# A change to a kernel

A Trainium2 kernel in raw Bass. Each change is traced through the code before it is run; then its result is given, and at the end why.

## The inputs

From the reference program:

~~~python
D_MODEL = 1024
BATCH = 1
SEQ = 1024
DEPTH = 1
SSM_GROUP = 16
SSM_GROUPS = 32
SSM_WIDTH = SSM_GROUP * SSM_GROUPS
SSM_STATE = 64
HEAD_DIM = 64
HEADS_PER_GROUP = 8
ATTN_PATTERNS = ((128, 1), (512, 4), (2048, 16))
N_ATTN_GROUPS = 3
ATTN_WIDTH = HEADS_PER_GROUP * HEAD_DIM
QKV_WIDTH = N_ATTN_GROUPS * ATTN_WIDTH
QBLK = 128
IN_WIDTH = SSM_WIDTH + 3 * QKV_WIDTH + 2 * D_MODEL
SPLIT_POINTS = (SSM_WIDTH, SSM_WIDTH + QKV_WIDTH, SSM_WIDTH + 2 * QKV_WIDTH,
                SSM_WIDTH + 3 * QKV_WIDTH, SSM_WIDTH + 3 * QKV_WIDTH + D_MODEL)
N_EXPERTS = 64
TOP_K = 8
N_EXPERT_GROUPS = 8
TOPK_GROUPS = 4
EXPERT_HIDDEN = 256
SHARED_HIDDEN = 256
ROUTED_SCALE = 2.5
DISPATCH_BLK = 128
LN_EPS = 1e-5
DEEPNORM_ALPHA = (2 * DEPTH) ** 0.25
DEEPNORM_BETA = (8 * DEPTH) ** -0.25
kernel_name = "s5_dilated_attn_gated_moe_deepnorm"
~~~

The reference program's inputs, by name, type and shape:

~~~text
x: float32 [1, 1024, 1024]
w_in: float32 [1, 1024, 7168]
b_in: float32 [1, 7168]
ssm_lam_re: float32 [1, 32, 64]
ssm_lam_im: float32 [1, 32, 64]
ssm_log_dt: float32 [1, 32]
ssm_b_re: float32 [1, 32, 64, 16]
ssm_b_im: float32 [1, 32, 64, 16]
ssm_c_re: float32 [1, 32, 16, 64]
ssm_c_im: float32 [1, 32, 16, 64]
ssm_d: float32 [1, 32, 16]
w_glu: float32 [1, 512, 512]
w_br_ssm: float32 [1, 512, 1024]
w_br_attn: float32 [1, 512, 1024]
w_out: float32 [1, 1024, 1024]
ln1_g: float32 [1, 1024]
ln1_b: float32 [1, 1024]
router_w: float32 [1, 1024, 64]
router_bias: float32 [1, 64]
exp_w_gate: float32 [1, 64, 1024, 256]
exp_w_up: float32 [1, 64, 1024, 256]
exp_w_down: float32 [1, 64, 256, 1024]
sh_w_gate: float32 [1, 1024, 256]
sh_w_up: float32 [1, 1024, 256]
sh_w_down: float32 [1, 256, 1024]
ln2_g: float32 [1, 1024]
ln2_b: float32 [1, 1024]
~~~

## The kernel

This version passes the check below. Parts that the changes do not touch are left out, as marked.

~~~python
from contextlib import ExitStack
import numpy as np
import concourse.bass as bass
from concourse import mybir
F32 = mybir.dt.float32
F32R = mybir.dt.float32r
BF16 = mybir.dt.bfloat16
FP16 = mybir.dt.float16
I32 = mybir.dt.int32
ALU = mybir.AluOpType
ACT = mybir.ActivationFunctionType
AX = mybir.AxisListType
P = 128
D = 1024
L = 1024
KD = D // P
NT = L // P
# ... lines 18 to 22 left out
NG, NH, DH = 3, 8, 64
HP = NH // 2
# ... lines 25 to 43 left out
        self.eng, self.sem, self.base, self.n = eng, sem, 0, 0
# ... lines 45 to 53 left out
        self.before, self.n, self.per_turn = self.base + self.n, 0, per_turn
# ... lines 55 to 61 left out
def mm3(eng, out, lh, ll, rh, rl, first, last):
    eng.matmul(out, lh, rh, start=first, stop=False, skip_group_check=True)
    eng.matmul(out, lh, rl, start=False, stop=False, skip_group_check=True)
    return eng.matmul(out, ll, rh, start=False, stop=last, skip_group_check=True)
# ... lines 66 to 77 left out
    def sem(self, name):
        self.sems.append(self.nc.alloc_semaphore(name))
        return self.sems[-1]
def constants(nc, m):
# ... lines 82 to 94 left out
    def write_masks(pool):
# ... lines 96 to 103 left out
        ch.do(pool.tensor_tensor(odd, odd, near, ALU.subtract))
# ... lines 105 to 157 left out
    for part in (6.28125, 1.9350051879882812e-3, 3.0199159819e-7):
# ... lines 159 to 173 left out
def s5_powers(pool, ch, t, pr, pi):
    pool.wait_ge(t["bar_ready"], 1)
    half = 1
    while half < T:
# ... lines 178 to 183 left out
        ch(pool.tensor_tensor(pr[:, :, new], wide[0], wide[1], ALU.subtract))
# ... lines 185 to 187 left out
class FirstWeights:
    RAW, WR, TURNS = 3, 2, NG * HP
    def __init__(self, m, io):
        self.raw = m.sb("w_raw_first", [P, 2048])
        self.hi, self.lo = m.sb("w_hi_first", [P, 1024], F32R), m.sb("w_lo_first", [P, 1024], F32R)
        self.v_raw = m.sb("v_w_raw", [P, self.RAW, 512])
        by_k = lambda t: t.rearrange("p (k n) -> p k n", k=KD)
        self.qk_raw, self.both = by_k(self.raw[:, 0:1024]), self.raw[:, 1024:2048].rearrange("p (a b) -> p a b", a=4)
        self.k_first = self.both.rearrange("p a (b c) -> p (a b) c", b=2)
        self.q_hi, self.q_lo = by_k(self.hi[:, :]), by_k(self.lo[:, :])
# ... lines 198 to 212 left out
    def split_hi(self, act):
        act.wait_ge(self.ld_qk, 16)
        act.activation(self.q_hi, self.qk_raw, ACT.Copy, scale=-LO).then_inc(self.hi_made, 1)
    def split_lo(self, dve):
        dve.wait_ge(self.hi_made, 1)
        dve.scalar_tensor_tensor(out=self.q_lo, in0=self.qk_raw, scalar=-LO, in1=self.q_hi.bitcast(F32),
                                 op0=ALU.mult, op1=ALU.subtract).then_inc(self.lo_made, 1)
def mixer_input(nc, m, cst, io, xT_hi, xT_lo, keep, scr, first):
    with ExitStack() as stack:
# ... lines 222 to 278 left out
        def split_hi(act, k):
# ... lines 280 to 282 left out
            act.activation(w_hi[:, k % WR, :], w_raw[:, k % RAW, :], ACT.Copy).then_inc(w_hi_made, 1)
# ... lines 284 to 287 left out
        def s5_inputs(dve, ch):
# ... lines 289 to 292 left out
            for o, x, y, op in ((par["fac_re"], less, lbi, ALU.add), (par["fac_im"], lbi, less, ALU.subtract)):
# ... lines 294 to 300 left out
            for part, op in enumerate((ALU.subtract, ALU.add)):
# ... lines 302 to 311 left out
        def s5_outputs(dve, ch, step):
# ... lines 313 to 321 left out
            elif part == 0:
                ch.do(dve.tensor_tensor(c_pow[:, 0], pp[0], pp[1], ALU.subtract))
            else:
                ch.do(dve.scalar_tensor_tensor(out=c_pow[:, 1], in0=pp[0], scalar=-1.0, in1=pp[1],
                                               op0=ALU.mult, op1=ALU.subtract))
# ... lines 327 to 393 left out
        def opening_tensor(pe, fill):
            for k in range(KD):
                hi_lo = ((xT_hi, w_hi, x_hi_made, w_hi_made), (xT_hi, w_lo, None, w_lo_made), (xT_lo, w_hi, x_lo_made, None))
# ... lines 397 to 408 left out
                for s in range(NT):
                    ins = mm3(pe, u_bank(s), xT_hi[:, k, s:L:NT], xT_lo[:, k, s:L:NT],
# ... lines 411 to 455 left out
        def opening_scalar(act):
# ... lines 457 to 459 left out
            def high(k):
                act.wait_ge(ld_x[k], 16)
                act.activation(xT_hi[:, k, :], x_cols[:, k, :], ACT.Copy).then_inc(x_hi_made, 1)
            def reversed_powers():
                act.wait_ge(pow_ready, 1)
                for n, name in enumerate(("re", "im")):
                    src = par["pow_" + name]
                    act.activation(par["rpow_" + name][:, :, :], src[:, :, T - 1::-1], ACT.Copy).then_inc(rpow_ready, 1)
                    for j in range(2):
                        sign = -1.0 if n and j else 1.0
                        act.activation(par["scan_fac"][:, n, PAIRS * j:PAIRS * j + PAIRS], src[:, :, T], ACT.Copy, scale=sign).then_inc(rpow_ready, 1)
# ... lines 471 to 483 left out
            def keep_states(it):
                act.wait_ge(v_done, it + 1)
                act.activation(keep["states"][:, :, 2 * it:2 * it + 2, 1:NCH + 1],
                               ps_v.rearrange("p a r k -> p r a k"), ACT.Copy).then_inc(v_copied, 1)
            def responses(it):
                act.wait_ge(turned, it + 1)
                act.activation(ut_of(it), ps_ut[it % 2], ACT.Copy).then_inc(copied_u, 1)
                if it:
                    keep_states(it - 1)
                act.activation(wt_stage[:, :, :, :], ps_wt[it % 2], ACT.Copy).then_inc(copied_w, 1)
                act.wait_ge(k_done, it + 1)
                act.activation(k_resp[:, 4 * it:4 * it + 4, :].rearrange("p (j r) c -> p r j c", r=2), ps_k[0:SSM_C], ACT.Copy).then_inc(k_copied, 1)
# ... lines 496 to 499 left out
        def opening_vector(dve):
            ch = Chain(dve, dve_ch)
            def split_lo(k):
                dve.wait_ge(w_hi_made, k + 1)
                dve.tensor_tensor(w_lo[:, k % WR, :], w_raw[:, k % RAW, :], w_hi[:, k % WR, :].bitcast(F32),
                                  ALU.subtract).then_inc(w_lo_made, 1)
# ... lines 506 to 508 left out
            def low(k):
                dve.wait_ge(x_hi_made, k + 1)
                dve.tensor_tensor(xT_lo[:, k, :], x_cols[:, k, :], xT_hi[:, k, :].bitcast(F32), ALU.subtract).then_inc(x_lo_made, 1)
# ... lines 512 to 536 left out
            def stage(it):
# ... lines 538 to 545 left out
                ch(dve.tensor_tensor(w_stage[:, it % 2, :, 0, :], w_prod[:, 0, :, :], w_prod[:, 1, :, :], ALU.subtract))
# ... lines 547 to 559 left out
class LateBuffers:
    def __init__(self, nc):
        with ExitStack() as stack:
            t = Memory(nc, stack)
            both = lambda name, k, n=P: [t.sb(f"{name}_{part}", [P, k, n], F32R) for part in ("hi", "lo")]
# ... lines 565 to 577 left out
            self.hi, self.lo = ([t_[part] for t_ in (gs, ga, bs, ba)] for part in range(2))
# ... lines 579 to 591 left out
def attention(nc, m, cst, io, xT_hi, xT_lo, keep, scr, first, late, merged, opening):
    with ExitStack() as stack:
# ... lines 594 to 596 left out
        NBLK, NU, TURNS = 8, 16, NG * HP
        GU = NU * HP
# ... lines 599 to 610 left out
        both = first.both
# ... lines 612 to 615 left out
        ps_all = a.ps("ps_mixer", [P, 8, 512])
# ... lines 617 to 634 left out
        y_raw, y_tok, y_T = keep["ut_all"], keep["u_tok"], merged[:, 0:4, :]
        HALVES = 2 * HP
        s5_op = first.v_raw[:, :, :].rearrange("p a b -> p (a b)").rearrange("p (j n) -> p j n", j=2)
        PAIR_AT = (7, 15, 19, 23, 27, 31, 33, 36, 38, 41, 44, 46, 49, 51, 53, 55)
        LATE = 16 * (HP - 1)
# ... lines 640 to 655 left out
        def block_cols(g, blk, before=False):
# ... lines 657 to 671 left out
        def width(w):
            h, blk, h2 = unit(w)
            return 256 if has_before(h // HP, blk) else P
# ... lines 675 to 683 left out
        def act_split_v(act, n):
# ... lines 685 to 690 left out
            act.activation(w_hi[:, n % WR, :], w_raw[:, n % RAW, :], ACT.Copy).then_inc(vw_hi_made, 1)
        def dve_split_v(dve, n):
            dve.wait_ge(vw_hi_made, n + 1)
            dve.tensor_tensor(w_lo[:, n % WR, :], w_raw[:, n % RAW, :], w_hi[:, n % WR, :].bitcast(F32),
                              ALU.subtract).then_inc(vw_lo_made, 1)
# ... lines 696 to 702 left out
        def pe_v_step(pe, g, half, k, banks):
            n = 2 * KD * g + KD * half + k
            pe.wait_ge(vw_lo_made, n + 1)
            for bank in banks:
                blk = 4 * half + bank
                if k == 0 and half:
                    pe.wait_ge(v_evac, NBLK * g + bank + 1)
                if k == 0 and not half and g:
                    if bank < 2:
                        pe.wait_ge(m_ready, GU * g - 1 + bank)
                    else:
                        pe.wait_ge((tc_even, tc_odd)[bank - 2], GU * g // 2)
                lhs = [tokens(x[:, k, :], g, blk) for x in (xT_hi, xT_lo)]
                ins = mm3(pe, ps_st[:, bank, :], lhs[0], lhs[1], w_hi[:, n % WR, :], w_lo[:, n % WR, :], k == 0, k == KD - 1)
# ... lines 717 to 741 left out
        def sp_turn(sp, h):
            for half in range(2):
# ... lines 744 to 748 left out
                sp_store(sp, h // HP, h % HP, half)
        def raw_of(n):
            return k_first if n == 1 else qk_raw
        def act_split(act, n):
# ... lines 753 to 759 left out
            act.activation(qk_hi[which], raw_of(n), ACT.Copy, scale=1.0 if which else -LO).then_inc(qk_hi_made, 1)
        def dve_split(dve, n):
            which = n % 2
            dve.wait_ge(qk_hi_made, n + 1)
            hi = qk_hi[which].bitcast(F32)
            if which:
                ins = dve.tensor_tensor(qk_lo[which], raw_of(n), hi, ALU.subtract)
            else:
                ins = dve.scalar_tensor_tensor(out=qk_lo[which], in0=raw_of(n), scalar=-LO, in1=hi, op0=ALU.mult, op1=ALU.subtract)
            ins.then_inc(qk_lo_made, 1)
        def pe_project(pe, step, h):
# ... lines 771 to 777 left out
            for k in (2 * part, 2 * part + 1):
                ins = mm3(pe, ps_p[:, half, :], qk_hi[which][:, k, :], qk_lo[which][:, k, :],
                          xT_hi[:, k, 512 * half:512 * half + 512], xT_lo[:, k, 512 * half:512 * half + 512],
# ... lines 781 to 786 left out
        def act_high(act, h, which, half):
            n, g, two = 4 * h + 2 * which + half, h // HP, (q_two, k_two)[which][h % 2]
# ... lines 789 to 799 left out
        def dve_low(dve, h, which, half):
            n, g, par = 4 * h + 2 * which + half, h // HP, h % 2
            for h2 in range(2):
# ... lines 803 to 806 left out
                dve.scalar_tensor_tensor(out=half_out(out, g, half), in0=half_in(ps_p[rows, half, :], g), scalar=bias_of(which, h, rows),
                                         in1=half_out(two[rows, :], g, half).bitcast(F32), op0=ALU.add, op1=ALU.subtract).then_inc(proj_lo, 1)
# ... lines 809 to 813 left out
        def pe_score(pe, w):
            h, blk, h2 = unit(w)
            g, par, before = h // HP, h % 2, has_before(h // HP, blk)
# ... lines 817 to 836 left out
        def pe_values(pe, w):
            h, blk, h2 = unit(w)
            g, hp = divmod(h, HP)
# ... lines 840 to 880 left out
        def dve_max(dve, w):
            h, blk, h2 = unit(w)
            g, n = h // HP, width(w)
            if w % NU % 8 == 0 and 0 < h <= 2 * HP:
                dve.wait_ge(stored[w % NU // 8], 16 * h)
            elif w % NU % 8 == 0 and h:
                dve.wait_ge(o_used, 2 * (h - 2 * HP - 1) + w % NU // 8 + 1)
# ... lines 888 to 904 left out
        def dve_units(dve, g, chw):
            for w in range(GU * g, GU * (g + 1) + 2):
# ... lines 907 to 934 left out
                if own and h % HP == HP - 1 and h + 1 < TURNS and u in (5, 8):
# ... lines 936 to 943 left out
        def act_turned(act, w):
# ... lines 945 to 948 left out
            act.activation(probs_T[:, 0, 0:n], ps_st[:, 2, 0:n], ACT.Copy).then_inc(tc_even, 1)
        def act_units(act, g):
            for w in range(GU * g, GU * (g + 1) + 1):
# ... lines 952 to 974 left out
                if own and h % HP == HP - 1 and h + 1 < TURNS and u in (4, 7):
                    act_split_v(act, 2 * KD * (g + 1) + u // 7)
        def half_of(n):
            hp, half = divmod(n, 2)
            return hp, half, NU * (2 * HP + hp) + 8 * (half + 1)
        def sp_load_prev(sp, n):
# ... lines 981 to 985 left out
            for g in range(NG - 1):
                for j in range(2):
                    sp.wait_ge(stored[j], 16 * (HP * g + hp + 1))
# ... lines 989 to 1027 left out
                                start=False, stop=(g2 == 1), skip_group_check=True)
            ins.then_inc(s5_done, 1)
        def dve_s5(dve, p):
            w = GU * (NG - 1) + PAIR_AT[p] - 2
            dve.wait_ge(s5_done, p + 1)
            dve.wait_ge(o_ready, w + 1)
            dve.tensor_copy(y_raw[:, 2 * P * p:2 * P * p + 2 * P], ps_o[:, w % 2, 2 * P:4 * P]).then_inc(s5_evac, 1)
        by_head = lambda t: t.rearrange("p b (h c) -> p b h c", c=ROW)
        by_group = lambda t: t.rearrange("p b g (h c) -> p b g h c", c=ROW)
        def weights(n):
            w = late.wts[:, n % 2, :]
            three = lambda at: w[:, at:at + 24].rearrange("p (b g h) -> p b g h", b=4, g=3)
            return three(0), three(24), three(48), three(72), w[:, 96:104].rearrange("p (b h) -> p b h", b=4), w[:, 104:112].rearrange("p (b h) -> p b h", b=4)
        def dve_shift(dve, ch, n):
            hp, half, units = half_of(n)
            shift, _, _, _, low, _ = weights(n)
            dve.wait_ge(ld_prev[n % 2], 32 * (n // 2 + 1))
            dve.wait_ge(m_ready, units)
            before, own = by_group(late.prev[:, n % 2])[:, :, :, :, DH + 1], by_head(o_stage[:, 4 * half:4 * half + 4, :])[:, :, :, DH + 1]
            ch.do(dve.tensor_tensor(low, before[:, :, 0], before[:, :, 1], ALU.min))
            ch.do(dve.tensor_tensor(low, low, own, ALU.min))
            ch(dve.tensor_tensor(shift[:, :, 0:2], before, low.unsqueeze(2).broadcast_to((P, 4, 2, 2)), ALU.subtract))
            dve.tensor_tensor(shift[:, :, 2], own, low, ALU.subtract).then_inc(shift_ready, 1)
        def act_shift(act, n):
            shift, raised, _, _, _, _ = weights(n)
            act.wait_ge(shift_ready, n + 1)
            if n:
                act.wait_ge(wts_ready, n)
            act.activation(raised.rearrange("p b g h -> p (b g h)"), shift.rearrange("p b g h -> p (b g h)"), ACT.Exp, scale=-1.0).then_inc(exp_ready, 1)
        def dve_weights(dve, ch, n):
            hp, half, units = half_of(n)
            _, raised, shares, wts, total, inverse = weights(n)
            before, own = by_group(late.prev[:, n % 2])[:, :, :, :, DH], by_head(o_stage[:, 4 * half:4 * half + 4, :])[:, :, :, DH]
            dve.wait_ge(exp_ready, n + 1)
            dve.wait_ge(p_ready, units)
            ch(dve.tensor_tensor(shares[:, :, 0:2], raised[:, :, 0:2], before, ALU.mult))
            ch.do(dve.tensor_tensor(shares[:, :, 2], raised[:, :, 2], own, ALU.mult))
            ch.do(dve.tensor_tensor(total, shares[:, :, 0], shares[:, :, 1], ALU.add))
            ch.do(dve.tensor_tensor(total, total, shares[:, :, 2], ALU.add))
            ch.do(dve.reciprocal(inverse, total))
            if n >= 2:
                dve.wait_ge(y_ready, n - 1)
            dve.tensor_tensor(wts, raised, inverse.unsqueeze(2).broadcast_to((P, 4, 3, 2)), ALU.mult).then_inc(wts_ready, 1)
        def pool_merge(pool, ch, n):
            hp, half, units = half_of(n)
            wts = weights(n)[3]
            prev, own = late.prev[:, n % 2], by_head(o_stage[:, 4 * half:4 * half + 4, :])[:, :, :, 0:DH]
            pool.wait_ge(wts_ready, n + 1)
            pool.wait_ge(o_evac, units)
            flat = prev.rearrange("p b g (h c) -> p b (g h) c", c=ROW)[:, :, :, 0:DH]
            ch.do(pool.tensor_tensor(own, own, wts[:, :, 2].unsqueeze(3).broadcast_to((P, 4, 2, DH)), ALU.mult))
            ch.do(pool.tensor_tensor(flat, flat, wts[:, :, 0:2].rearrange("p b g h -> p b (g h)").unsqueeze(3).broadcast_to((P, 4, 4, DH)), ALU.mult))
            ch.do(pool.tensor_tensor(flat[:, :, 0:2], flat[:, :, 0:2], own, ALU.add))
            pool.sem_inc(o_used, 1)
            ch.do(pool.tensor_tensor(flat[:, :, 0:2], flat[:, :, 0:2], flat[:, :, 2:4], ALU.add))
            pool.sem_inc(y_ready, 1)
        LAST_ORDER = (0, 1, 2, 3)
        NAMES = ("gs", "ga", "bs", "ba")
        KS, BANK = (KD, KD, 4, 4), (6, 4, 2, 0)
        raw, hi, lo, sig, bias = late.raw, late.hi, late.lo, late.sig, late.bias
        (y_hi, y_lo), (ya_hi, ya_lo) = late.y2, late.ya
        rhs = ((xT_hi, xT_lo), (xT_hi, xT_lo), late.y2, late.ya)
        ld_m, hi_made, lo_made, done = ([a.sem(f"m_{n}_{what}") for n in NAMES] for what in ("ld", "hi", "lo", "done"))
# ... lines 1091 to 1096 stand in the diff
        tile = lambda t, s: t[:, :, P * s:P * s + P]
        by_slot = lambda row, h: row.rearrange("p (t s) -> p s t", s=NT)[:, 4 * h:4 * h + 4, :]
        bank = lambda b: ps_all[:, b, :]
        four = lambda b: ps_all[:, b, :].rearrange("p (c t) -> p c t", c=4)
        part = lambda t, n: t[:, n % 4, 512 * (n // 4):512 * (n // 4) + 512]
        half = lambda h: slice(512 * h, 512 * h + 512)
        tokens_of_head = lambda t, hp, f: t[:, hp, half(f)]
        w_in = io["w_in"][0].rearrange("(q k) n -> q k n", k=KD)
        src = (lambda j: w_in[:, :, bass.ds(C_GS + P * j, P)], lambda j: w_in[:, :, bass.ds(C_GA + P * j, P)],
               lambda j: io["w_br_ssm"][0].rearrange("(c p) n -> p c n", p=P)[:, :, bass.ds(P * j, P)],
               lambda j: io["w_br_attn"][0].rearrange("(c p) n -> p c n", p=P)[:, :, bass.ds(P * j, P)])
        def sp_last_group(sp):
            for n in range(2):
                sp_load_prev(sp, n)
            for p in range(2):
                sp_load_op(sp, p)
            for w in range(GU):
                if w in (1, 9, 17, 25):
                    sp_load_qk(sp, 2 * TURNS - 4 + w // 8)
                if w == LATE - 15:
                    sp.wait_ge(qk_lo_made, 2 * TURNS)
                    load(sp, 0, 0)
                if w in PAIR_AT and PAIR_AT.index(w) + 2 < PAIRS:
                    sp_load_op(sp, PAIR_AT.index(w) + 2)
                if w == LATE:
                    sp.wait_ge(proj_done, 4 * TURNS)
                    sp.wait_ge(s_ready, NU * (TURNS - 1))
                    sp_load_glu(sp)
                if w == PAIR_AT[-1]:
                    sp.wait_ge(s5_done, PAIRS)
                    for n in (1, 2, 3):
                        load(sp, n, 0)
                if w % 8 == 6 and w >= 14:
                    n = w // 8 - 1
                    sp_store_y(sp, n)
                    if n + 2 < HALVES:
                        sp_load_prev(sp, n + 2)
            for i in range(2):
                sp_load_y(sp, i)
            sp_store_y(sp, HALVES - 1)
        def sp_load_glu(sp):
            w_d = io["w_glu"][0].rearrange("(c p) n -> p c n", p=P)
            for k in range(4):
                sp.dma_start(late.glu_raw[k], w_d[:, k, :]).then_inc(ld_glu, 16)
        def act_glu(act, k):
            if k == 0:
                act.wait_ge(ld_glu, 64)
            act.activation(late.glu_hi[:, k, :], late.glu_raw[k], ACT.Copy).then_inc(glu_hi_made, 1)
        def dve_glu(dve, k):
            dve.wait_ge(glu_hi_made, k + 1)
            dve.tensor_tensor(late.glu_lo[:, k, :], late.glu_raw[k], late.glu_hi[:, k, :].bitcast(F32), ALU.subtract).then_inc(glu_lo_made, 1)
        def load(sp, w, j):
            sp.dma_start(raw[w], src[w](j)).then_inc(ld_m[w], 16)
        def sp_load_y(sp, i):
            hp = LAST_ORDER[i]
            for j in range(2):
                sp.wait_ge(y_stored[j], 32 * (hp + 1))
            if i >= 2:
                sp.wait_ge(ya_turned, 2 * (i - 1))
            sp.dma_start(late.y_att[i % 2], scr["y"].rearrange("(p s) c -> p s c", s=NT)[:, :, P * hp:P * hp + P]).then_inc(ld_y[i % 2], 16)
        def sp_tail(sp):
            for w in (0, 1):
                sp.wait_ge(lo_made[w], 1)
                load(sp, w, 1)
            for i in (2, 3):
                sp_load_y(sp, i)
            for w in (2, 3):
                sp.wait_ge(lo_made[w], 1)
                load(sp, w, 1)
            for j in range(KD - 2):
                for w in range(4):
                    sp.wait_ge(lo_made[w], j + 2)
                    load(sp, w, j + 2)
        def turns(eng, turn):
            with eng.Fori(1, KD - 1) as j:
                turn(eng, j, True)
            turn(eng, KD - 1, False)
        def pe_product(pe, w, h):
            for k in range(KS[w]):
                ins = mm3(pe, bank(BANK[w] + h), hi[w][:, k, :], lo[w][:, k, :], rhs[w][0][:, k, half(h)], rhs[w][1][:, k, half(h)],
                          k == 0, k == KS[w] - 1)
            ins.then_inc(done[w], 1)
        def pe_turn(pe, j, more):
            for w in range(4):
                pe.wait_ge(lo_made[w], j + 1)
                pe.wait_ge(sig_made[w] if w < 2 else (prod_made, out_made)[w - 2], 2 * j)
                for h in range(2):
# ... lines 1184 to 1192 stand in the diff
        def pe_first_gate(pe, k):
            if k == 0:
                pe.wait_ge(lo_made[0], 1)
            for h in range(2):
                ins = mm3(pe, bank(BANK[0] + h), hi[0][:, k, :], lo[0][:, k, :], xT_hi[:, k, half(h)], xT_lo[:, k, half(h)], k == 0, k == KD - 1)
                if k == KD - 1:
                    ins.then_inc(done[0], 1)
        def pe_turn_slot(pe, s):
            pe.wait_ge(gelu_made, s + 1)
            if s >= 4:
                pe.wait_ge(y_lo_made, s - 3)
# ... lines 1204 to 1222 stand in the diff
                if n >= 2:
                    pe.wait_ge(z_sig, n - 1)
                c, cols = n % 4, half(n // 4)
                for k in range(4):
                    ins = mm3(pe, bank(2 + n % 2), late.glu_hi[:, k, P * c:P * c + P], late.glu_lo[:, k, P * c:P * c + P],
                              y_hi[:, k, cols], y_lo[:, k, cols], k == 0, k == 3)
                ins.then_inc(z_done, 1)
# ... lines 1230 to 1241 stand in the diff
                pe_product(pe, 3, h)
            turns(pe, pe_turn)
        def split_hi(act, w, n):
            act.wait_ge(ld_m[w], 16 * n)
            act.activation(hi[w][:, :, :], raw[w], ACT.Copy).then_inc(hi_made[w], 1)
        def split_lo(dve, w, n):
            dve.wait_ge(hi_made[w], n)
            dve.tensor_tensor(lo[w][:, :, :], raw[w], hi[w][:, :, :].bitcast(F32), ALU.subtract).then_inc(lo_made[w], 1)
        def act_gate(act, w, j, h):
            act.wait_ge(done[w], 2 * j + h + 1)
            act.activation(sig[:, w, half(h)], bank(BANK[w] + h), ACT.Sigmoid, bias=bias[:, w:w + 1]).then_inc(sig_made[w], 1)
        def act_turn(act, j, more):
            act.wait_ge(gate_bias_ready, j + 1)
            for w in range(4):
                if w < 2:
                    for h in range(2):
                        act.wait_ge(prod_made if w == 0 else added, 2 * j if w == 0 else j)
                        act_gate(act, w, j, h)
                if more:
                    act.wait_ge(done[w], 2 * j + 2)
                    split_hi(act, w, j + 2)
        def act_heads(act, i):
            hp = LAST_ORDER[i]
# ... lines 1265 to 1270 stand in the diff
            act.wait_ge(o_ready, GU * NG)
            for s in range(NT):
                act.activation(y_tok[:, s, :].rearrange("p (g c) -> p g c", c=SSM_C),
# ... lines 1274 to 1281 stand in the diff
                    act.wait_ge(z_done, n + 1)
                    act.activation(part(z_out, n), bank(2 + n % 2), ACT.Sigmoid).then_inc(z_sig, 1)
# ... lines 1284 to 1297 stand in the diff
                for h in range(2):
                    act_gate(act, w, 0, h)
            for w in (1, 2, 3):
                act.wait_ge(done[w], 2)
                split_hi(act, w, 2)
            turns(act, act_turn)
        def dve_heads(dve, i):
            hp = LAST_ORDER[i]
            for f in range(2):
                dve.wait_ge(ya_hi_made, 2 * i + f + 1)
                dve.tensor_tensor(tokens_of_head(ya_lo, hp, f), bank(f), tokens_of_head(ya_hi, hp, f).bitcast(F32), ALU.subtract).then_inc(ya_lo_made, 1)
        def dve_products(dve, j, more):
            whole = merged[:, bass.ds(j, 1), :].rearrange("p o t -> p (o t)")
            slots = lambda h: bank(h).rearrange("p (s t) -> p s t", s=4)
            dve.wait_ge(sig_made[0], 2 * j + 2)
            for h in range(2):
                dve.wait_ge(done[2], 2 * j + h + 1)
                out = merged[:, bass.ds(j, 1), :].rearrange("p o (t s) -> p (o s) t", s=NT)[:, 4 * h:4 * h + 4, :]
                dve.tensor_tensor(out, slots(BANK[2] + h), by_slot(sig[:, 0, :], h), ALU.mult).then_inc(prod_made, 1)
            if more:
                split_lo(dve, 2, j + 2)
            dve.wait_ge(sig_made[1], 2 * j + 2)
            for h in range(2):
                dve.wait_ge(done[3], 2 * j + h + 1)
                dve.tensor_tensor(by_slot(sig[:, 1, :], h), slots(BANK[3] + h), by_slot(sig[:, 1, :], h), ALU.mult).then_inc(out_made, 1)
            dve.wait_ge(out_made, 2 * j + 2)
            dve.wait_ge(prod_made, 2 * j + 2)
            dve.tensor_tensor(whole, whole, sig[:, 1, :], ALU.add).then_inc(added, 1)
            if more:
                split_lo(dve, 3, j + 2)
        def dve_turn(dve, j, more):
            for w in range(2):
                if more:
                    split_lo(dve, w, j + 2)
            dve_products(dve, j, more)
        def dve_tail(dve, chw):
            dve_weights(dve, chw, HALVES - 1)
            dve.wait_ge(gelu_made, NT)
# ... lines 1336 to 1356 stand in the diff
            turns(dve, dve_turn)
        with nc.Block() as block:
            @block.sync
            def _(sp):
                opening_sync(sp)
                sp_load_bias(sp, 0)
                sp_load_qk(sp, 2)
                for g in range(NG):
                    for n in range(2 * KD * g + RAW, 2 * KD * (g + 1)):
                        sp_load_v(sp, n)
                        if n == RAW:
                            sp_load_qk(sp, 3)
                    if g + 1 < NG:
                        sp_load_bias(sp, g + 1)
                        for n in range(2 * KD * (g + 1), 2 * KD * (g + 1) + RAW):
                            sp_load_v(sp, n)
                    if g < NG - 1:
                        for h in range(HP * g, HP * (g + 1)):
                            sp_turn(sp, h)
                            if h == 1:
                                sp_expand_k(sp)
                sp_last_group(sp)
                sp_tail(sp)
            @block.tensor
            def _(pe):
                def first_quarter(pe):
                    pe.wait_ge(first.u_evac, 3)
                    for step in range(4):
                        pe_project(pe, step, 0)
                opening_tensor(pe, first_quarter)
                pe.wait_ge(first.states_kept, SSM_G // 4)
                for step in range(4, 16):
                    pe_project(pe, step, 0)
                for g in range(NG):
                    pe_values_weights(pe, g)
                    if g == 0:
                        for step in range(EARLY):
                            pe_project(pe, step, 1)
                    pe_units(pe, g)
                pe_tail(pe)
            @block.scalar
            def _(act):
                opening_scalar(act)
                act_split(act, 1)
                for half in range(2):
                    act_high(act, 0, 0, half)
                act_split(act, 2)
                act_high(act, 0, 1, 0)
                for n in range(WR):
                    act_split_v(act, n)
                act_high(act, 0, 1, 1)
                for g in range(NG):
                    for n in range(2 * KD * g + WR, 2 * KD * (g + 1)):
                        act_split_v(act, n)
                    act_units(act, g)
                act_tail(act)
            @block.vector
            def _(dve):
                opening_vector(dve)
                chw = Chain(dve, wts_sem)
                dve.wait_ge(cst["ready"], 1)
                dve.wait_ge(first.ld_bias_T, 16)
                b_q = keep["bias_T"][:, C_Q // P:C_Q // P + TURNS]
# ... lines 1420 to 1445 left out
            def _(pool):
# ... lines 1447 to 1456 left out
                with pool.Fori(2, NCH + 1) as k:
                    ch.loop(k - 2, 4)
                    now = lambda lo, hi: st[:, lo:hi, bass.ds(k, 1)]
                    before = st[:, :, bass.ds(k - 1, 1)].rearrange("p a o -> p (a o)").unsqueeze(1).broadcast_to((P, 2, 2 * PAIRS))
                    col = lambda j, lo, hi: scan_prod[:, j, lo:hi].unsqueeze(2)
# ... lines 1462 to 1480 left out
class ItemRows:
    def __init__(self, m, merged, scr):
# ... lines 1483 to 1487 left out
        with ExitStack() as first:
            early = Memory(m.nc, first)
            self.act = [early.sb("act_" + n, [P, KD, L], F32R) for n in ("hi", "lo")]
# ... lines 1491 to 1543 left out
    def select(self, dve, chi, n, width):
        e = dve.value_load(self.item_e[0:1, bass.ds(n, 1)], min_val=0, max_val=NE - 1)
        chi.do(dve.tensor_tensor(self.place[:, :], self.pos_m[:, :, bass.ds(e, 1)].rearrange("p s o -> p (s o)"),
                                 self.item_base[:, bass.ds(n, 1)].broadcast_to((P, NT)), ALU.subtract))
# ... lines 1548 to 1572 left out
def project_and_route(nc, m, cst, io, merged, it, scr):
    with ExitStack() as stack:
# ... lines 1575 to 1591 left out
        hi, lo = [part_w(w_hi, i) for i in range(2)], [part_w(w_lo, i) for i in range(2)]
# ... lines 1593 to 1633 left out
        names = ("m_hi", "m_lo", "wo_hi", "wo_lo", "done", "read", "eps", "summed", "centred", "squared", "root", "ready",
# ... lines 1635 to 1638 left out
        (mh, ml, wh, wl, done, read, eps_ready, summed, centred, squared, root, ready,
# ... lines 1640 to 1714 left out
        def routing_pool(pool):
# ... lines 1716 to 1743 left out
            for n in range(3):
                ch.do(pool.tensor_copy(piece(n), rest[n]))
                if n < 2:
                    ch.do(pool.tensor_tensor(rest[n + 1], rest[n], piece(n), ALU.subtract))
# ... lines 1748 to 1754 left out
        def routing_tensor(pe):
            def product(s, j):
                pair = s if s < 4 else s % 2
                for hf in range(2):
                    ins = mm3(pe, ps[:, pair, hf, :], act_hi[:, j, P * s:P * s + P], act_lo[:, j, P * s:P * s + P],
                              w_hi[:, j, 512 * hf:512 * hf + 512], w_lo[:, j, 512 * hf:512 * hf + 512], j == 0, j == KD - 1)
                if j == KD - 1:
                    ins.then_inc(done, 1)
# ... lines 1763 to 1773 left out
            def logits(half):
# ... lines 1775 to 1779 left out
                for k in range(KD):
                    ins = mm3(pe, ps_l[0:NE, half, :], r_hi[:, k, :], r_lo[:, k, :], act_hi[:, k, cols], act_lo[:, k, cols],
                              k == 0, k == KD - 1)
                ins.then_inc(logits_done, 1)
            def gate_up(n, which=(0, 1)):
# ... lines 1785 to 1789 left out
                for w in which:
                    pe.wait_ge(sh_lo_made, w + 1)
                    for k in range(KD):
                        ins = mm3(pe, ps_s[:, 2 * (n % 2) + w, :], hi[w][:, k, P * c:P * c + P], lo[w][:, k, P * c:P * c + P],
# ... lines 1794 to 1796 left out
            def down(s):
# ... lines 1798 to 1800 left out
                for half in range(2):
                    for c in range(2):
                        ins = mm3(pe, ps_s[:, 2 * (s % 2) + half, :], h_hi[:, c, tile], h_lo[:, c, tile],
# ... lines 1804 to 1859 left out
        def routing_scalar(act):
            for j in range(KD):
                act.activation(tiles_of(act_hi[:, j, :]), tokens_of(merged[:, j, :]), ACT.Copy).then_inc(mh, 1)
                act.wait_ge(ld_w[j % 2], 16 * (j // 2 + 1))
                act.activation(w_hi[:, j, :], w_raw[:, j % 2, :], ACT.Copy).then_inc(wh, 1)
            act.wait_ge(ld_r, 16)
            act.activation(r_hi[:, :, :], r_raw[:, :, :], ACT.Copy).then_inc(r_hi_made, 1)
            act.wait_ge(eps_ready, 1)
            def statistics(s):
# ... lines 1869 to 1871 left out
                act.activation(junk[:, :], rows(s), ACT.Copy, accum_out=cell(s, SUM)).then_inc(summed, 1)
                act.wait_ge(summed, s + 1)
                act.activation(cell(s, NEG_MEAN), cell(s, SUM), ACT.Copy, scale=-1.0 / D).then_inc(centred, 1)
# ... lines 1875 to 1878 left out
            def rows_hi(s):
                for n in (2 * s, 2 * s + 1):
                    act.wait_ge(turned, n + 1)
                    if n == 0:
                        act.wait_ge(done, 4)
                    act.activation(act_hi[:, 4 * (n % 2):4 * (n % 2) + 4, P * s:P * s + P],
                                   ps_t[:, n % 2, :].rearrange("p (k t) -> p k t", k=4), ACT.Copy).then_inc(x_hi_made, 1)
            def split_hi(w, out, src, sem):
                act.wait_ge(sem, 16)
                act.activation(out, src, ACT.Copy).then_inc(sh_hi_made, 1)
# ... lines 1889 to 1898 left out
            split_hi(0, hi[0], raw[0], ld_sh[0])
# ... lines 1900 to 1905 left out
            act.activation(logits_T[:, 0:512], ps_l[0:NE, 0, :], ACT.Copy).then_inc(logits_copied, 1)
            rows_hi(7)
            split_hi(1, hi[1], raw[1], ld_sh[1])
            act.wait_ge(logits_done, 2)
            act.activation(logits_T[:, 512:1024], ps_l[0:NE, 1, :], ACT.Copy).then_inc(logits_copied, 1)
# ... lines 1911 to 1914 left out
            for n in range(4):
# ... lines 1916 to 1922 left out
                act.activation(h_hi[:, n // 2, 512 * (n % 2):512 * (n % 2) + 512], h[:, :], ACT.Copy).then_inc(h_hi_made, 1)
        def routing_vector(dve):
# ... lines 1925 to 1927 left out
            for j in range(KD):
                dve.wait_ge(mh, j + 1)
                tt(tiles_of(act_lo[:, j, :]), tokens_of(merged[:, j, :]), tiles_of(act_hi[:, j, :]).bitcast(F32), ALU.subtract).then_inc(ml, 1)
                dve.wait_ge(wh, j + 1)
                tt(w_lo[:, j, :], w_raw[:, j % 2, :], w_hi[:, j, :].bitcast(F32), ALU.subtract).then_inc(wl, 1)
            dve.wait_ge(r_hi_made, 1)
            tt(r_lo[:, :, :], r_raw[:, :, :], r_hi[:, :, :].bitcast(F32), ALU.subtract).then_inc(r_lo_made, 1)
            def residual(s):
                dve.wait_ge(ld_x[slot_of[s]], 16 * (1 + slot_of[:s].count(slot_of[s])))
                dve.wait_ge(done, s + 1)
# ... lines 1938 to 1953 left out
            def rows_lo(s):
                for n in (2 * s, 2 * s + 1):
                    dve.wait_ge(x_hi_made, n + 1)
                    out = lambda t: t[:, 4 * (n % 2):4 * (n % 2) + 4, P * s:P * s + P]
                    tt(out(act_lo), ps_t[:, n % 2, :].rearrange("p (k t) -> p k t", k=4), out(act_hi).bitcast(F32),
                       ALU.subtract).then_inc(x_lo_made, 1)
            def split_lo(w, out, src, high):
                dve.wait_ge(sh_hi_made, w + 1)
                tt(out, src, high.bitcast(F32), ALU.subtract).then_inc(sh_lo_made, 1)
# ... lines 1963 to 1983 left out
            split_lo(0, lo[0], raw[0], hi[0])
# ... lines 1985 to 1987 left out
            split_lo(1, lo[1], raw[1], hi[1])
            def share(n):
# ... lines 1990 to 1996 left out
                tt(h_lo[:, n // 2, cols], h[:, :], h_hi[:, n // 2, cols].bitcast(F32), ALU.subtract).then_inc(h_lo_made, 1)
# ... lines 1998 to 2045 left out
            ch(tt(kind[:, 0:NC], at_most[:, 0:NC], at_most[:, 1:NC + 1], ALU.subtract))
            ch(dve.tensor_reduce(cnt[:, 1:2], over[:, :], AX.X, ALU.add))
            ch.do(dve.tensor_reduce(kind[:, NC:NC + 1], big[:, :], AX.X, ALU.add))
            tt(kind[:, NC + 1:NC + 2], cnt[:, 1:2], kind[:, NC:NC + 1], ALU.subtract).then_inc(over_ready, 1)
# ... lines 2050 to 2064 left out
            ch.do(tt(where[:, 0:NC], upto[0:NE, :], sizes[0:NE, :], ALU.subtract))
# ... lines 2066 to 2073 left out
            ch(tt(where[:, NC:NC + 1], where[:, NC:NC + 1], where[:, NC + 1:NC + 2], ALU.subtract))
# ... lines 2075 to 2128 left out
def experts(nc, m, cst, io, scr, it, ln2, merged, out, routing):
    with ExitStack() as stack:
# ... lines 2131 to 2135 left out
        hi = [a.sb(f"w_hi_{j}", [P, 2048], F32R) for j in range(2)]
        lo = [a.sb(f"w_lo_{j}", [P, 2048], F32R) for j in range(2)]
# ... lines 2138 to 2148 left out
        (hi_made, lo_made, gu_done, silu_made, h_ready, h_hi_made, h_made, turned, x_by_act, x_by_dve, y_done, y_evac, idx_kept, dve_idx_sem) = (
            a.sem("ex_" + n) for n in
            ("hi", "lo", "gu", "silu", "h", "h_hi", "h_lo", "turned", "x_act", "x_dve", "y_done", "y_evac", "idx_kept", "dve_idx"))
        rest_done, rest_evac, rest_turned, rest_by_act = (a.sem("ex_rest_" + n) for n in ("done", "evac", "turned", "by_act"))
# ... lines 2153 to 2173 left out
        with nc.Block() as block:
# ... lines 2175 to 2238 left out
            def _(pe):
# ... lines 2240 to 2252 left out
                def turn(n, j, width, ahead1, ahead2, pair, rests):
# ... lines 2254 to 2283 left out
                    for half in range(2):
                        cols = slice(512 * half, 512 * half + 512)
                        for c in range(2):
                            if half == 0:
                                pe.wait_ge(h_made, 2 * n + c + 1)
                            ins = mm3(pe, ps_y[0:rows, half, :], h_hi[:, c, 0:rows], h_lo[:, c, 0:rows],
                                      d3(hi[j][:, :])[:, c, cols], d3(lo[j][:, :])[:, c, cols], c == 0, c == 1)
# ... lines 2291 to 2303 left out
            def _(act):
                routing_scalar(act)
                def split_hi(j, uses):
                    act.wait_ge(ld[j][DOWN], 16 * uses)
                    for piece in range(2):
                        act.activation(piece_of(hi[j], piece), piece_of(raw[j][DOWN], piece), ACT.Copy).then_inc(hi_made, 1)
                def rows_in(n, width):
                    act.wait_ge(turned, 2 * n + 1)
                    out, in_ = rows_piece(0, min(width, P))
                    act.activation(out, in_, ACT.Copy).then_inc(x_by_act, 1)
                    if width > P:
                        act.wait_ge(rest_turned, n + 1)
                        out, in_ = rest_piece(width)
                        act.activation(out, in_, ACT.Copy).then_inc(rest_by_act, 1)
                def turn(n, j, width, ahead1, pair, rests):
# ... lines 2319 to 2328 left out
                    if width > P:
                        act.wait_ge(rest_out[j], 16 * pair)
                        act.wait_ge(rest_done, n + 1)
                        act.activation(y_rest[j][:, :], ps_y[:, 2, 0:QD], ACT.Copy, scale=gate[j][:, 1:2]).then_inc(rest_evac, 1)
                    for half in range(2):
                        act.wait_ge(y_done, 2 * n + half + 1)
                        act.activation(y_main[j][0:rows, 512 * half:512 * half + 512], ps_y[0:rows, half, :], ACT.Copy,
# ... lines 2336 to 2347 left out
            def _(dve):
# ... lines 2349 to 2351 left out
                def split_lo(n, j):
                    for piece in range(2):
                        dve.wait_ge(hi_made, 2 * n + piece + 1)
                        tt(piece_of(lo[j], piece), piece_of(raw[j][DOWN], piece), piece_of(hi[j], piece).bitcast(F32),
                           ALU.subtract).then_inc(lo_made, 1)
# ... lines 2357 to 2369 left out
                def hidden(n, c, width):
# ... lines 2371 to 2377 left out
                    tt(h_lo[:, c, 0:rows], h[:, c, 0:rows], h_hi[:, c, 0:rows].bitcast(F32), ALU.subtract).then_inc(h_made, 1)
# ... lines 2379 to 2404 left out
class OutputNorm:
# ... lines 2406 to 2414 left out
    def part(self, s, j):
        return self.agg[:, s, j:j + 1]
# ... lines 2417 to 2424 left out
    def statistics(self, act):
        part, rows, junk = self.part, self.rows, self.junk
        act.wait_ge(self.eps_ready, 1)
        def total(s):
# ... lines 2429 to 2431 left out
            act.activation(junk, rows[:, s, :], ACT.Copy, accum_out=part(s, self.SUM)).then_inc(self.summed, 1)
        def centre(s):
            act.wait_ge(self.summed, s)
            act.activation(part(s, self.NEG_MEAN), part(s, self.SUM), ACT.Copy, scale=-1.0 / D).then_inc(self.centred, 1)
# ... lines 2436 to 2453 left out
        part, rows, ln2 = self.part, self.rows, self.ln2
# ... lines 2455 to 2474 left out
def hybrid_layer(nc, io, scr, out):
    with ExitStack() as stack:
# ... lines 2477 to 2479 left out
        with ExitStack() as mixer:
# ... lines 2481 to 2484 left out
            with ExitStack() as branches:
                b = Memory(nc, branches)
                xT_hi, xT_lo = b.sb("xT_hi", [P, KD, L], F32R), b.sb("xT_lo", [P, KD, L], F32R)
# ... lines 2488 to 2490 left out
                with ExitStack() as opening:
                    o = Memory(nc, opening)
                    first = FirstWeights(o, io)
                    parts = mixer_input(nc, o, cst, io, xT_hi, xT_lo, keep, scr, first)
                    attention(nc, o, cst, io, xT_hi, xT_lo, keep, scr, first, late, merged, parts)
# ... lines 2496 to 2534 left out
~~~

## The check

Each version is built for the chip and then run in the instruction-level simulator with its race detector on. The run must end, and the outputs must be finite and agree with the reference within bounds. A version can fail by a data race, a semaphore race, a deadlock, NaN or inf, wrong values, a read of memory that it has not written, or a refusal by the build. The simulator fills memory that was never written with NaN and refuses most reads of bytes that still belong to an earlier tile.

## Change 1, to the kernel above

~~~diff
--- before.py
+++ after.py
@@ -1091,6 +1091,7 @@
         gate_bias_ready, sig_made, prod_made, out_made, added = a.sem("m_gate_bias_ready"), [a.sem("m_sig0"), a.sem("m_sig1")], a.sem("m_prod_made"), a.sem("m_out"), a.sem("m_added")
         ld_glu, glu_hi_made, glu_lo_made = a.sem("ld_glu"), a.sem("glu_hi_made"), a.sem("glu_lo_made")
         gelu_made, y_turned, y_hi_made, y_lo_made = a.sem("gelu_made"), a.sem("y_turned"), a.sem("y_hi_made"), a.sem("y_lo_made")
+        y_odd_kept = a.sem("y_odd_kept")
         z_done, z_sig, y2_made, y2_hi_made, y2_split = (a.sem(n) for n in ("glu_z", "glu_sig", "glu_y2", "glu_y2_hi", "glu_y2_lo"))
         ld_y, ya_turned, ya_hi_made, ya_lo_made = [a.sem("ld_y0"), a.sem("ld_y1")], a.sem("ya_turned"), a.sem("ya_hi_made"), a.sem("ya_lo_made")
         z_out = y_tok.rearrange("p s c -> p (s c)").rearrange("p (k t) -> p k t", k=4)
@@ -1184,9 +1185,9 @@
                     pe_product(pe, w, h)
         def pe_turn_heads(pe, i):
             pe.wait_ge(ld_y[i % 2], 16 * (i // 2 + 1))
-            if i:
-                pe.wait_ge(ya_lo_made, 2 * i)
             for f in range(2):
+                if i:
+                    pe.wait_ge(ya_lo_made, 2 * (i - 1) + f + 1)
                 for c in range(4):
                     ins = pe.transpose(ps_all[:, f, P * c:P * c + P], late.y_att[i % 2][:, 4 * f + c, :], ident[:, :])
                 ins.then_inc(ya_turned, 1)
@@ -1204,19 +1205,21 @@
             for c in range(4):
                 ins = pe.transpose(ps_all[:, s % 4, P * c:P * c + P], y_tok[:, s, P * c:P * c + P], ident[:, :])
             ins.then_inc(y_turned, 1)
+        HELD = KD - 2
+        def pe_second_gate(pe, k, h):
+            ins = mm3(pe, bank(BANK[1] + h), hi[1][:, k, :], lo[1][:, k, :], xT_hi[:, k, half(h)], xT_lo[:, k, half(h)], k == 0, k == KD - 1)
+            if k == KD - 1:
+                ins.then_inc(done[1], 1)
         def pe_tail(pe):
             pe.wait_ge(lo_made[1], 1)
             pe.wait_ge(o_evac, GU * NG)
             pe.wait_ge(s5_evac, PAIRS)
             pe.wait_ge(m_ready, GU * NG)
-            for k in range(KD):
+            for k in range(HELD):
                 for h in range(2):
-                    ins = mm3(pe, bank(BANK[1] + h), hi[1][:, k, :], lo[1][:, k, :], xT_hi[:, k, half(h)], xT_lo[:, k, half(h)], k == 0, k == KD - 1)
-                    if k == KD - 1:
-                        ins.then_inc(done[1], 1)
-                if k >= 1:
-                    pe_turn_slot(pe, k - 1)
-            pe_turn_slot(pe, NT - 1)
+                    pe_second_gate(pe, k, h)
+                    if 1 <= 2 * k + h <= NT:
+                        pe_turn_slot(pe, 2 * k + h - 1)
             pe.wait_ge(glu_lo_made, 4)
             pe.wait_ge(y_lo_made, NT)
             for n in range(8):
@@ -1230,12 +1233,18 @@
                 if n == 1:
                     pe_turn_heads(pe, 0)
             pe.wait_ge(lo_made[2], 1)
+            pe.wait_ge(z_sig, 7)
+            pe.wait_ge(y2_split, 4)
+            pe_product(pe, 2, 0)
+            pe_turn_heads(pe, 1)
+            for k in range(HELD, KD):
+                for h in range(2):
+                    pe_second_gate(pe, k, h)
+            pe_turn_heads(pe, 2)
+            pe_turn_heads(pe, 3)
             pe.wait_ge(z_sig, 8)
-            for h in range(2):
-                pe.wait_ge(y2_split, 4 * h + 4)
-                pe_product(pe, 2, h)
-                pe_turn_heads(pe, h + 1)
-            pe_turn_heads(pe, 3)
+            pe.wait_ge(y2_split, 8)
+            pe_product(pe, 2, 1)
             pe.wait_ge(lo_made[3], 1)
             pe.wait_ge(ya_lo_made, 8)
             for h in range(2):
@@ -1265,6 +1274,7 @@
             for f in range(2):
                 act.wait_ge(ya_turned, 2 * i + f + 1)
                 act.activation(tokens_of_head(ya_hi, hp, f), bank(f), ACT.Copy).then_inc(ya_hi_made, 1)
+        SPLIT_AT = {4: (0, 1), 5: (2,), 6: (3,), 8: (4,), 9: (5,), 10: (6,), 11: (7,)}
         def act_tail(act):
             act_shift(act, HALVES - 1)
             act.wait_ge(s5_evac, PAIRS)
@@ -1274,8 +1284,11 @@
                                y_raw.rearrange("p (g t c) -> p t g c", t=T, c=SSM_C)[:, s], ACT.Gelu_apprx_tanh).then_inc(gelu_made, 1)
             act.wait_ge(s_ready, GU * NG)
             act.wait_ge(s5_done, PAIRS)
+            act.wait_ge(gelu_made, NT)
             for s in range(NT):
                 act.wait_ge(y_turned, s + 1)
+                if s % 2:
+                    act.activation(tile(y_T, s), four(s % 4), ACT.Copy).then_inc(y_odd_kept, 1)
                 act.activation(tile(y_hi, s), four(s % 4), ACT.Copy).then_inc(y_hi_made, 1)
             for n in range(12):
                 if n < 8:
@@ -1284,14 +1297,15 @@
                 if n == 2:
                     act.wait_ge(done[0], 2)
                     split_hi(act, 0, 2)
-                if n >= 4:
-                    if n == 8:
-                        act.wait_ge(z_done, 8)
-                    act.wait_ge(y2_made, n - 3)
-                    act.activation(part(y_hi, n - 4), part(y_T, n - 4), ACT.Copy).then_inc(y2_hi_made, 1)
+                for m in SPLIT_AT.get(n, ()):
+                    act.wait_ge(z_done, 4 if m < 4 else 8)
+                    act.wait_ge(y2_made, m + 1)
+                    act.activation(part(y_hi, m), part(y_T, m), ACT.Copy).then_inc(y2_hi_made, 1)
                 if n in (5, 7):
                     split_hi(act, 2 + n // 6, 1)
-            for i in range(HP):
+                if n == 7:
+                    act_heads(act, 0)
+            for i in range(1, HP):
                 act_heads(act, i)
             act.wait_ge(gate_bias_ready, 1)
             for w in range(2):
@@ -1336,21 +1350,25 @@
             dve.wait_ge(glu_lo_made, 4)
             for s in range(NT):
                 dve.wait_ge(y_hi_made, s + 1)
-                dve.tensor_copy(tile(y_T, s), four(s % 4))
+                if s % 2 == 0:
+                    dve.tensor_copy(tile(y_T, s), four(s % 4))
                 dve.tensor_tensor(tile(y_lo, s), four(s % 4), tile(y_hi, s).bitcast(F32), ALU.subtract).then_inc(y_lo_made, 1)
             dve.wait_ge(y_lo_made, NT)
+            dve.wait_ge(y_odd_kept, NT // 2)
             for n in range(12):
                 if n < 8:
                     dve.wait_ge(z_sig, n + 1)
                     dve.tensor_tensor(part(y_T, n), part(y_T, n), part(z_out, n), ALU.mult).then_inc(y2_made, 1)
                 if n == 2:
                     split_lo(dve, 0, 2)
-                if n >= 4:
-                    dve.wait_ge(y2_hi_made, n - 3)
-                    dve.tensor_tensor(part(y_lo, n - 4), part(y_T, n - 4), part(y_hi, n - 4).bitcast(F32), ALU.subtract).then_inc(y2_split, 1)
+                for m in SPLIT_AT.get(n, ()):
+                    dve.wait_ge(y2_hi_made, m + 1)
+                    dve.tensor_tensor(part(y_lo, m), part(y_T, m), part(y_hi, m).bitcast(F32), ALU.subtract).then_inc(y2_split, 1)
                 if n in (5, 7):
                     split_lo(dve, 2 + n // 6, 1)
-            for i in range(HP):
+                if n == 7:
+                    dve_heads(dve, 0)
+            for i in range(1, HP):
                 dve_heads(dve, i)
             split_lo(dve, 1, 2)
             dve_products(dve, 0, True)
~~~

### Trace

1. The diff, in order.
- A new semaphore `y_odd_kept`.
- `pe_turn_heads`: the `ya_lo_made` wait moves inside the f loop, with value 2(i-1)+f+1. Banks 0 and 1.
- `pe_tail`, first part: the gate-1 group (banks 4, 5) stops after k=5 (`HELD`=6), and a slot transpose (banks 0..3) follows each half instead of each k.
- `pe_tail`, second part: order is product(2,0), heads 1, gate k=6,7, heads 2, heads 3, product(2,1). Waits touched: `z_sig`, `y2_split`.
- `act_tail`: a `gelu_made` wait, odd-slot copies into `y_T`, a `SPLIT_AT` schedule, and heads 0 after n=7.
- `dve_tail`: only even slots are copied, a `y_odd_kept` wait, the same schedule, heads 0 after n=7.

2. Slot coverage. 2k+h runs 0..11 for k=0..5. The condition `1 <= 2 * k + h <= NT` holds for 1..8, giving slots 0..7 once each. Slot 0 comes after k=0,h=1 and slot 7 after k=4,h=0. Slot s writes bank s%4. Slot 0 now follows two gate products instead of four, but its guards are waits ahead of the loop (`o_evac`, `s5_evac`, `m_ready`) plus `gelu_made`, so none depended on the number of products.

3. Does holding gate 1 open lose its partial sum? Between k=5 and k=6 the tensor engine writes banks 0..3 (slots), 2 and 3 (z), 0 and 1 (heads), and 2 (product(2,0)). The Trainium skill's PSUM page says a `first_mm` clears only the bank it writes, by quadrant. No start lands in 4 or 5 in between, and k=6 has start False. `done[1]` rises only at k=7, twice. Gate 1's reader waits `done[w]` at h+1, and `hi[1]` is rewritten only after `act.wait_ge(done[w], 2)`. `lo[1]` is rewritten after `hi_made[1]` 2, which follows from that. The operands stay in place.

4. Slot evacuation, s=0. The scalar engine waits `y_turned` 1 and writes y_hi. The vector engine waits `y_hi_made` 1, copies y_T tile 0 and writes y_lo. s=1: the scalar engine copies bank 1 to y_T tile 1, then to y_hi; the vector engine only subtracts. s=7: the same with bank 3. Can slot 5 overwrite bank 1 while the odd copy reads it? The tensor engine waits `y_lo_made` 2, which needs `y_hi_made` 2, from the scalar instruction issued after the odd copy. The skill's PSUM page gives ScalarE and VectorE queues as strict FIFO, and the y_hi increment fires on completion, behind the copy. The two engines do not read one bank together: the vector engine touches bank s%4 only after `y_hi_made` s+1, and the scalar engine returns to that bank only after `y_turned` s+5, which needs `y_lo_made` s+1. Closed.

5. Who writes y_T before the multiply? Even tiles come from the vector engine, covered by `dve.wait_ge(y_lo_made, NT)` behind the FIFO copies. Odd tiles come from the scalar engine, covered by `dve.wait_ge(y_odd_kept, NT // 2)`: four odd slots, value 4. Tiles are disjoint columns. Could the scalar write hit bytes still in use in `merged[:, 0:4, :]`? The old writer had waited `gelu_made` 8 and `glu_lo_made` 4. The first is mirrored by the new wait, whose eight increments precede it on the same queue. The second guards reads of `glu_raw`; the load of that buffer waits `proj_done` and `s_ready`, which fits projection and score buffers rather than merged. Its allocation is left out, so this remains unseen. Printed lines show no earlier user of those rows.

6. Split schedule. `SPLIT_AT` lists m=0..7 once, rising, so counts m+1 match. Parts m<4 are half 0 of y_hi, read by z products 0..3 (`half(n // 4)`); the guard is `z_done` 4. Parts 4..7 wait 8. At n=4, m=0,1 need `y2_made` 2, made at vector trips 0 and 1. At n=6, m=3 needs 4, from trip 3. At n=11, m=7 needs 8, from trip 7. The y_lo writes wait `y2_hi_made` m+1, so they inherit `z_done`. No circular wait: vector trip n needs `z_sig` n+1, and the scalar sigmoid precedes its splits in each trip. The loop variable `m` is local to each function and no printed use of the outer `m` sits there.

7. Product(2,0): it writes bank 2, last used by z n=6, whose read is sigmoid 7; `z_sig` 7 is exact. It reads half 0 for four k; `y2_split` 4 covers m=0..3. Sigmoid 8 may still read bank 3, a different bank. Product(2,1) writes bank 3 after `z_sig` 8 and reads half 1 after `y2_split` 8. `lo_made[2]` 1 comes from trip n=5.

8. Heads. Head i, f writes bank f after `ya_lo_made` 2(i-1)+f+1: i=1 gives 1,2; i=2 gives 3,4; i=3 gives 5,6. Vector increment 2i'+f+1 is exactly the read of bank f for i'=i-1, and it follows the scalar read by `ya_hi_made`. Products(3) wait 8. Bank reuse closes. Heads 0 after slots: `y_lo_made` 8 frees banks 0 and 1.

9. Is there a cycle? Heads 0 is transposed after z n=1, so scalar heads 0 after n=7 finds `ya_turned` 2. Vector heads 0 follows its trip 7 and needs only `ya_hi_made` 1,2. Tensor heads 1 needs `ya_lo_made` 2 and `ld_y[1]` 16, loaded in `sp_last_group`. Vector trips 8..11 need `y2_hi_made` 5..8, which need `z_done` 8 and `y2_made` 5..8, already met. Heads 2 needs `ld_y[0]` 32: that load waits `ya_turned` 2. Heads 3's load waits `ya_turned` 4, given by heads 1. Between them stands nothing on the sync queue. `load(0,1)` and `load(1,1)` need `lo_made` 1 for w=0,1, both before the z loop. The weights for w=2,3, j=0 were loaded before `sp_tail`. No cycle.

10. Does the earlier heads 0 write ya too soon? The scalar engine has passed `split_hi(act, 0, 2)` at n=2, needing `ld_m[0]` 32, and that load is issued after `sp_store_y(sp, HALVES - 1)`. Attention's matrix products and evacuations ended before slot 0. The layout of `late.ya` is left out, but ya and y2 come from the same late set, and nothing printed aliases them.

11. Merged row 0 is y_T's first row. `dve_products(0)` writes it after `done[2]`, which follows `y2_split` 8, after all scalar reads of y_T. The extra semaphore is one of the 256 on the core, of which some are reserved; the total cannot be formed.

12. Every moved wait matches its count and no fault was found. The riskiest new access is the scalar engine's odd-tile write to `y_T`, closed for its reader by `dve.wait_ge(y_odd_kept, NT // 2)`. The rest of the doubt is hidden aliasing of `merged` or `ya`. The forecast is a pass.

Verdict before the run: it passes the check (chance of passing: 85 in 100).

### Result

The version passed the check. It also gave the right result on a Trainium2 chip.

## Why change 1 passed

A near version failed with a data race:

~~~text
PsumBankConflict: PSUM bank conflict (core 0): DVE READ(ps_mixer) and the earlier Activation READ(ps_mixer) both use PSUM bank 1, partitions 0-31, and nothing orders them: the earlier instruction is Activation instruction #539 and engine DVE is only synchronized with Activation instructions through #538.
Prior Instruction I-6771 : ACT Activation out=[dt.float32@merged_set+128:[[8192, 128], [1024, 4], [1, 128]]] in=[dt.float32@ps_mixer_set+512:[[4096, 128], [1, 512]], 0, 1, 0] func=ActivationFunctionType.Copy  update:S[y_odd_kept]++1
[cut]
~~~

From that version to this one:

~~~diff
--- before.py
+++ after.py
@@ -1203,6 +1203,4 @@
             if s >= 4:
                 pe.wait_ge(y_lo_made, s - 3)
-                if s % 2:
-                    pe.wait_ge(y_odd_kept, s // 2 - 1)
             for c in range(4):
                 ins = pe.transpose(ps_all[:, s % 4, P * c:P * c + P], y_tok[:, s, P * c:P * c + P], ident[:, :])
@@ -1290,7 +1288,7 @@
             for s in range(NT):
                 act.wait_ge(y_turned, s + 1)
-                act.activation(tile(y_hi, s), four(s % 4), ACT.Copy).then_inc(y_hi_made, 1)
                 if s % 2:
                     act.activation(tile(y_T, s), four(s % 4), ACT.Copy).then_inc(y_odd_kept, 1)
+                act.activation(tile(y_hi, s), four(s % 4), ACT.Copy).then_inc(y_hi_made, 1)
             for n in range(12):
                 if n < 8:
~~~

The tightest place is bank s%4 for odd s, now read by two scalar-engine instructions and one vector-engine subtract. The scalar queue issues `act.activation(tile(y_T, s), four(s % 4), ACT.Copy)` first and the y_hi copy, which increments `y_hi_made`, second. The vector engine waits `dve.wait_ge(y_hi_made, s + 1)`. The Trainium skill's PSUM page calls ScalarE a strict FIFO and fires an engine instruction's increment on completion, so that wait covers both scalar reads.

The near version had the two copies the other way round. `y_hi_made` then covered only the earlier instruction, and the vector read of the bank could meet the odd copy. Its message says this: DVE READ against an Activation READ that updates `y_odd_kept`, bank 1, with DVE synchronized only through #538 while the copy is #539. Bank 1 and output offset 128 fit s=1. The vector reader is likely the y_lo subtract, which the message does not name.

Two reads count as a conflict: the message reports it, and the PSUM page measures ScalarE-read with VectorE-read raising the error. The near version's extra `pe.wait_ge(y_odd_kept, s // 2 - 1)` guarded only the tensor engine. With the new order, `y_lo_made` s-3 already implies the odd copy, so that wait can go.

The trace in hindsight. The forecast was right. Step 4 decided it: the y_hi increment "fires on completion, behind the copy", and the vector engine enters the bank only after it. Step 3 lists the slots' banks 0..3 among the writes between k=5 and k=6, which is false: by step 2's own count slot 7 follows k=4,h=0, so every slot comes before k=5. None of those writes touches banks 4 and 5, so its conclusion stands. Step 11 says that `done[2]` follows `y2_split` 8, which is false for h=0: `done[2]` 1 comes from product(2,0), behind `y2_split` 4 only. The write to merged row 0 is safe against the scalar reads of y_T because `dve_products(dve, 0, True)` comes later on the vector queue than the wait for `y2_hi_made` 8. Step 9's absence of a cycle stands. Steps 5 and 10 rested on left-out allocations of `glu_raw`, `merged` and `late.ya`; the pass settles those doubts for the simulator, and the chip run gave the right result.

To carry over. When a second engine read of a PSUM bank is added beside one that signals another engine, check that something orders the other engine's access after it, for instance that it is issued before the signalling instruction on its in-order queue, or that the other engine waits on its own semaphore; between two engines, read against read counts as a conflict when nothing orders them.
